# Modulation column sums: transposes through one or both `tps` banks and a Vector-engine reduction replace the ones-matmuls, with a new schedule of sums and takes

A Trainium2 kernel in raw Bass, reviewed for correctness before it was run.

## The reference

~~~python
import math
import jax, jax.numpy as jnp
from jax import lax
import numpy as np
D_MODEL = 2048
BATCH = 1
SEQ = 256
DEPTH = 2
D_MIX = D_MODEL
HEAD_DIM = 128
N_HEADS_A = 8
N_HEADS_B = 8
D_A = N_HEADS_A * HEAD_DIM
D_B = N_HEADS_B * HEAD_DIM
IDX_HEADS = 16
IDX_DIM = 64
TOPK_MAX = 256
Q_BLOCK = 128
RET_CHUNK = 128
N_BUCKETS = 32
MAX_EXACT = 16
MAX_DISTANCE = 128
ROPE_BASE = 10000.0
EPS = 1e-6
IN_SIZES = (D_A, HEAD_DIM, HEAD_DIM, D_A, IDX_HEADS * IDX_DIM, IDX_DIM, IDX_HEADS, D_B, D_B, D_B, D_B)
N_IN = 2 * D_A + 2 * HEAD_DIM + IDX_HEADS * IDX_DIM + IDX_DIM + IDX_HEADS + 4 * D_B
def rmsnorm(x, g):
    xf = x.astype(jnp.float32)
    y = xf * lax.rsqrt(jnp.mean(xf * xf, axis=-1, keepdims=True) + EPS)
    return (y * g.astype(jnp.float32)).astype(x.dtype)
def head_groupnorm(x, g):
    xf = x.astype(jnp.float32)
    mu = jnp.mean(xf, axis=-1, keepdims=True)
    var = jnp.mean(jnp.square(xf - mu), axis=-1, keepdims=True)
    y = (xf - mu) * lax.rsqrt(var + EPS)
    B, S, H, D = x.shape
    return (y.reshape(B, S, H * D) * g.astype(jnp.float32)).astype(x.dtype)
def rotary(x, pos):
    half = x.shape[-1] // 2
    inv = ROPE_BASE ** (-jnp.arange(half, dtype=jnp.float32) / half)
    ang = pos.astype(jnp.float32)[..., None] * inv
    cos = jnp.cos(ang)[:, :, None, :]
    sin = jnp.sin(ang)[:, :, None, :]
    xf = x.astype(jnp.float32)
    x1, x2 = xf[..., :half], xf[..., half:]
    return jnp.concatenate([x1 * cos - x2 * sin, x1 * sin + x2 * cos], axis=-1).astype(x.dtype)
def t5_bucket(rel):
    rel = jnp.maximum(rel, 0)
    relf = jnp.maximum(rel, 1).astype(jnp.float32)
    large = MAX_EXACT + (jnp.log(relf / MAX_EXACT) / math.log(MAX_DISTANCE / MAX_EXACT)
                         * (N_BUCKETS - MAX_EXACT)).astype(jnp.int32)
    large = jnp.minimum(large, N_BUCKETS - 1)
    return jnp.where(rel < MAX_EXACT, rel, large)
def sparse_attention(q, k, v, q_idx, k_idx, w_idx, pos, rel_bias):
    B, S, H, Dh = q.shape
    n_blk = S // Q_BLOCK
    top_k = min(TOPK_MAX, S // 4)
    scale = HEAD_DIM ** -0.5
    key_pos = jnp.arange(S)
    def block(xs):
        qb, qib, wb, pb, start = xs
        t = start + jnp.arange(Q_BLOCK)
        dots = jnp.einsum('bqhd,bsd->bqhs', qib, k_idx).astype(jnp.float32)
        I = jnp.einsum('bqh,bqhs->bqs', wb.astype(jnp.float32), jax.nn.relu(dots))
        causal = key_pos[None, :] <= t[:, None]
        I = jnp.where(causal[None], I, -jnp.inf)
        _, sel = lax.top_k(I, top_k)
        valid = sel <= t[None, :, None]
        ks = jax.vmap(lambda kb, ib: kb[ib])(k, sel)
        vs = jax.vmap(lambda vb, ib: vb[ib])(v, sel)
        ps = jax.vmap(lambda pb_, ib: pb_[ib])(pos, sel)
        bias = rel_bias[t5_bucket(pb[:, :, None] - ps)]
        bias = jnp.moveaxis(bias, -1, 2).astype(jnp.float32)
        logits = jnp.einsum('bqhd,bqkd->bqhk', qb, ks).astype(jnp.float32) * scale + bias
        logits = jnp.where(valid[:, :, None, :], logits, -jnp.inf)
        p = jax.nn.softmax(logits, axis=-1).astype(v.dtype)
        return jnp.einsum('bqhk,bqkd->bqhd', p, vs)
    def to_blocks(a):
        return a.reshape((B, n_blk, Q_BLOCK) + a.shape[2:]).swapaxes(0, 1)
    xs = (to_blocks(q), to_blocks(q_idx), to_blocks(w_idx), to_blocks(pos),
          jnp.arange(n_blk) * Q_BLOCK)
    out = lax.map(block, xs)
    return out.swapaxes(0, 1).reshape(B, S, H, Dh)
def retention(q, k, v):
    B, S, H, D = q.shape
    C = RET_CHUNK
    nC = S // C
    log_g = jnp.log1p(-jnp.exp2(-5.0 - jnp.arange(H, dtype=jnp.float32)))
    i = jnp.arange(C, dtype=jnp.float32)
    diff = i[:, None] - i[None, :]
    dmask = jnp.where(diff >= 0, jnp.exp(log_g[:, None, None] * jnp.maximum(diff, 0.0)), 0.0)
    qc = q.astype(jnp.float32).reshape(B, nC, C, H, D)
    kc = k.astype(jnp.float32).reshape(B, nC, C, H, D)
    vc = v.astype(jnp.float32).reshape(B, nC, C, H, D)
    s_in = jnp.einsum('bnihd,bnjhd->bnhij', qc, kc) * dmask
    intra = jnp.einsum('bnhij,bnjhd->bnihd', s_in, vc)
    zeta = jnp.exp(log_g[None, :] * (C - 1.0 - i)[:, None])
    u = jnp.einsum('bnjhd,bnjhe->bnhde', kc * zeta[None, None, :, :, None], vc)
    g_chunk = jnp.exp(log_g * C)[None, :, None, None]
    def step(R, u_n):
        return g_chunk * R + u_n, R
    _, R_prev = lax.scan(step, jnp.zeros((B, H, D, D), jnp.float32), u.swapaxes(0, 1))
    R_prev = R_prev.swapaxes(0, 1)
    xi = jnp.exp(log_g[None, :] * (i + 1.0)[:, None])
    cross = jnp.einsum('bnihd,bnhde->bnihe', qc, R_prev) * xi[None, None, :, :, None]
    return (intra + cross).reshape(B, S, H, D)
def first_inputs(seed: int = 0) -> dict:
    key = jax.random.key(seed)
    ks = jax.random.split(key, 12)
    f32 = jnp.float32
    x = jax.random.normal(ks[0], (BATCH, SEQ, D_MODEL), f32)
    c = jax.random.normal(ks[1], (BATCH, D_MODEL), f32)
    positions = jnp.broadcast_to(jnp.arange(SEQ, dtype=jnp.int32)[None, :], (BATCH, SEQ))
    rel_bias = 0.5 * jax.random.normal(ks[2], (N_BUCKETS, N_HEADS_A), f32)
    norm_gain = 1.0 + 0.05 * jax.random.normal(ks[3], (DEPTH, D_MODEL), f32)
    w_mod = 0.5 * D_MODEL ** -0.5 * jax.random.normal(ks[4], (DEPTH, D_MODEL, 3 * D_MODEL), f32)
    b_mod = 0.02 * jax.random.normal(ks[5], (DEPTH, 3 * D_MODEL), f32)
    w_in = D_MODEL ** -0.5 * jax.random.normal(ks[6], (DEPTH, D_MODEL, N_IN), f32)
    q_norm_gain = 1.0 + 0.05 * jax.random.normal(ks[7], (DEPTH, HEAD_DIM), f32)
    k_norm_gain = 1.0 + 0.05 * jax.random.normal(ks[8], (DEPTH, HEAD_DIM), f32)
    ret_norm_gain = 1.0 + 0.05 * jax.random.normal(ks[9], (DEPTH, D_B), f32)
    w_out = D_MIX ** -0.5 * jax.random.normal(ks[10], (DEPTH, D_MIX, D_MODEL), f32)
    return {"x": x, "c": c, "positions": positions, "rel_bias": rel_bias,
            "norm_gain": norm_gain, "w_mod": w_mod, "b_mod": b_mod, "w_in": w_in,
            "q_norm_gain": q_norm_gain, "k_norm_gain": k_norm_gain,
            "ret_norm_gain": ret_norm_gain, "w_out": w_out}
def first_block(x, c, positions, rel_bias, norm_gain, w_mod, b_mod, w_in,
              q_norm_gain, k_norm_gain, ret_norm_gain, w_out):
    B, S, _ = x.shape
    split_points = [int(p) for p in np.cumsum(IN_SIZES)[:-1]]
    c_act = jax.nn.silu(c)
    for l in range(DEPTH):
        mod = c_act @ w_mod[l] + b_mod[l]
        shift, scale, gate = jnp.split(mod, 3, axis=-1)
        h = rmsnorm(x, norm_gain[l]) * (1.0 + scale[:, None, :]) + shift[:, None, :]
        proj = h @ w_in[l]
        q_a, k_a, v_a, g_a, q_i, k_i, w_i, q_b, k_b, v_b, g_b = jnp.split(proj, split_points, axis=-1)
        q_a = rmsnorm(q_a.reshape(B, S, N_HEADS_A, HEAD_DIM), q_norm_gain[l])
        k_a = rmsnorm(k_a, k_norm_gain[l])
        att = sparse_attention(q_a, k_a, v_a, q_i.reshape(B, S, IDX_HEADS, IDX_DIM), k_i, w_i,
                               positions, rel_bias)
        y_a = att.reshape(B, S, D_A) * jax.nn.silu(g_a)
        q_b = rotary(q_b.reshape(B, S, N_HEADS_B, HEAD_DIM), positions)
        k_b = rotary(k_b.reshape(B, S, N_HEADS_B, HEAD_DIM), positions) * (HEAD_DIM ** -0.5)
        ret = retention(q_b, k_b, v_b.reshape(B, S, N_HEADS_B, HEAD_DIM))
        y_b = head_groupnorm(ret, ret_norm_gain[l]).astype(x.dtype) * jax.nn.silu(g_b)
        y = jnp.concatenate([y_a, y_b], axis=-1) @ w_out[l]
        x = x + gate[:, None, :] * y
    return x
DEPTH_2 = 1
PLE_DIM = 256
D_CONV = D_MODEL // 2
CONV_K = 3
D_REC = D_MODEL // 2
HG_HEAD_DIM = 128
HG_HEADS = D_REC // HG_HEAD_DIM
HG_VDIM = D_REC // HG_HEADS
CHUNK = 64
LB_FLOOR = 1e-30
IN_SPLITS = [D_CONV, D_CONV, D_CONV, D_CONV,
             D_REC, D_REC, D_REC, D_REC,
             D_MODEL, D_MODEL]
IN_COLS = sum(IN_SPLITS)
def rmsnorm_2(x, g):
    xf = x.astype(jnp.float32)
    y = xf * lax.rsqrt(jnp.mean(xf * xf, axis=-1, keepdims=True) + EPS)
    return (y * g.astype(jnp.float32)).astype(x.dtype)
def causal_dwconv3(u, w):
    up = jnp.pad(u, ((0, 0), (CONV_K - 1, 0), (0, 0)))
    s = u.shape[1]
    return up[:, 0:s] * w[0] + up[:, 1:s + 1] * w[1] + up[:, 2:s + 2] * w[2]
def hgrn2_chunked(q, k, v, log_f):
    bn, sn, h, kd = q.shape
    vd = v.shape[-1]
    n = sn // CHUNK
    def to_chunks(t):
        return t.reshape(bn, n, CHUNK, h, t.shape[-1]).transpose(1, 0, 3, 2, 4)
    qc, kc, vc, fc = to_chunks(q), to_chunks(k), to_chunks(v), to_chunks(log_f)
    causal = jnp.tril(jnp.ones((CHUNK, CHUNK), dtype=bool))[:, :, None]
    causal_f = causal.astype(jnp.float32)
    def step(state, inp):
        qn, kn, vn, fn = inp
        b = jnp.cumsum(fn, axis=2)
        inter = jnp.einsum('bhtk,bhkv->bhtv', qn * jnp.exp(b), state)
        diff = b[:, :, :, None, :] - b[:, :, None, :, :]
        decay = jnp.exp(jnp.where(causal, diff, 0.0)) * causal_f
        a = jnp.einsum('bhtk,bhtsk,bhsk->bhts', qn, decay, kn)
        o = inter + jnp.einsum('bhts,bhsv->bhtv', a, vn)
        b_last = b[:, :, -1:, :]
        state = (jnp.exp(b_last[:, :, 0, :])[..., None] * state
                 + jnp.einsum('bhsk,bhsv->bhkv', kn * jnp.exp(b_last - b), vn))
        return state, o
    s0 = jnp.zeros((bn, h, kd, vd), jnp.float32)
    _, o = lax.scan(step, s0, (qc, kc, vc, fc))
    return o.transpose(1, 0, 3, 2, 4).reshape(bn, sn, h, vd)
def second_inputs(seed: int = 0) -> dict:
    key = jax.random.key(seed)
    ks = jax.random.split(key, 16)
    f32 = jnp.float32
    nrm = lambda k, shp: jax.random.normal(k, shp, f32)
    return {
        "x": nrm(ks[0], (BATCH, SEQ, D_MODEL)),
        "p": nrm(ks[1], (DEPTH_2, BATCH, SEQ, PLE_DIM)),
        "norm_mix_g": 1.0 + 0.02 * nrm(ks[2], (DEPTH_2, D_MODEL)),
        "w_in": nrm(ks[3], (DEPTH_2, D_MODEL, IN_COLS)) * D_MODEL ** -0.5,
        "conv_w": nrm(ks[4], (DEPTH_2, CONV_K, D_CONV)) * CONV_K ** -0.5,
        "lb_param": 0.1 * nrm(ks[5], (DEPTH_2, D_REC)),
        "hg_norm_g": 1.0 + 0.02 * nrm(ks[6], (DEPTH_2, D_REC)),
        "w_a_out": nrm(ks[7], (DEPTH_2, D_CONV, D_MODEL)) * D_CONV ** -0.5,
        "w_b_out": nrm(ks[8], (DEPTH_2, D_REC, D_MODEL)) * D_REC ** -0.5,
        "w_o": nrm(ks[9], (DEPTH_2, D_MODEL, D_MODEL)) * D_MODEL ** -0.5,
        "ple_norm_g": 1.0 + 0.02 * nrm(ks[10], (DEPTH_2, D_MODEL)),
        "w_ple_gate": nrm(ks[11], (DEPTH_2, D_MODEL, D_MODEL)) * D_MODEL ** -0.5,
        "w_ple_proj": nrm(ks[12], (DEPTH_2, PLE_DIM, D_MODEL)) * PLE_DIM ** -0.5,
        "final_norm_g": 1.0 + 0.02 * nrm(ks[13], (D_MODEL,)),
    }
def second_block(x, p, norm_mix_g, w_in, conv_w, lb_param, hg_norm_g, w_a_out, w_b_out,
              w_o, ple_norm_g, w_ple_gate, w_ple_proj, final_norm_g):
    dt = x.dtype
    bn, sn, _ = x.shape
    lb_sm = jax.nn.softmax(lb_param.astype(jnp.float32), axis=0)
    lb_all = jnp.cumsum(lb_sm, axis=0) - lb_sm[0]
    split_idx = [int(s) for s in np.cumsum(IN_SPLITS)[:-1]]
    for i in range(DEPTH_2):
        h = rmsnorm_2(x, norm_mix_g[i])
        u = h @ w_in[i]
        c_g, b_g, xa, za, q, fl, iv, og, ga, gb = jnp.split(u, split_idx, axis=-1)
        ya = b_g * causal_dwconv3(c_g * xa, conv_w[i]) * jax.nn.silu(za)
        lb = jnp.clip(lb_all[i], 0.0, 1.0 - 1e-6)
        flf = fl.astype(jnp.float32)
        log_f = jnp.logaddexp(jnp.log(jnp.maximum(lb, LB_FLOOR)),
                              jnp.log1p(-lb) + jax.nn.log_sigmoid(flf))
        kk = (1.0 - lb) * jax.nn.sigmoid(-flf)
        hshape = (bn, sn, HG_HEADS, HG_HEAD_DIM)
        o = hgrn2_chunked(jax.nn.silu(q.astype(jnp.float32)).reshape(hshape),
                          kk.reshape(hshape),
                          iv.astype(jnp.float32).reshape(bn, sn, HG_HEADS, HG_VDIM),
                          log_f.reshape(hshape))
        o = o * lax.rsqrt(jnp.mean(o * o, axis=-1, keepdims=True) + EPS)
        o = o.reshape(bn, sn, D_REC) * hg_norm_g[i].astype(jnp.float32)
        yb = o.astype(dt) * jax.nn.silu(og)
        m = jax.nn.sigmoid(ga) * (ya @ w_a_out[i]) + jax.nn.sigmoid(gb) * (yb @ w_b_out[i])
        x = x + m @ w_o[i]
        gate = jax.nn.sigmoid(rmsnorm_2(x, ple_norm_g[i]) @ w_ple_gate[i])
        x = x + gate * (p[i] @ w_ple_proj[i])
    return rmsnorm_2(x, final_norm_g)
def setup_inputs(seed=0):
    out = dict(first_inputs(seed))
    for name, value in second_inputs(seed + 1).items():
        if name != "x":
            out[name + "_2"] = value
    return out
def reference(
    x, c, positions, rel_bias, norm_gain, w_mod, b_mod, w_in, q_norm_gain, k_norm_gain,
    ret_norm_gain, w_out, p_2, norm_mix_g_2, w_in_2, conv_w_2, lb_param_2, hg_norm_g_2,
    w_a_out_2, w_b_out_2, w_o_2, ple_norm_g_2, w_ple_gate_2, w_ple_proj_2, final_norm_g_2,
):
    x = first_block(
        x, c, positions, rel_bias, norm_gain, w_mod, b_mod, w_in, q_norm_gain, k_norm_gain,
        ret_norm_gain, w_out,
    )
    return second_block(
        x, p_2, norm_mix_g_2, w_in_2, conv_w_2, lb_param_2, hg_norm_g_2, w_a_out_2, w_b_out_2,
        w_o_2, ple_norm_g_2, w_ple_gate_2, w_ple_proj_2, final_norm_g_2,
    )
_drawn_inputs = setup_inputs
def setup_inputs(seed=0):
    import zlib
    import numpy as np
    out = dict(_drawn_inputs(seed))
    spreads = {}
    factors = {'q_norm_gain': 8.0,
     'k_norm_gain': 8.0,
     'ret_norm_gain': 4.968,
     'norm_mix_g_2': 4.236,
     'hg_norm_g_2': 64.0,
     'ple_norm_g_2': 64.0,
     'final_norm_g_2': 7.743,
     'p_2': 8.0,
     'w_ple_gate_2': 8.0,
     'w_ple_proj_2': 8.0}
    for name, (base, spread) in spreads.items():
        noise = np.random.default_rng([zlib.crc32(name.encode()), seed]).standard_normal(out[name].shape)
        drawn = base * np.exp(spread * noise) if base else spread * noise
        out[name] = __import__('jax').numpy.asarray(drawn.astype(out[name].dtype))
    for name, factor in factors.items():
        out[name] = (out[name] * factor).astype(out[name].dtype)
    return out
~~~

## The kernel before

This version passed the check below.

Parts that the change does not touch are left out, as marked.

~~~python
from contextlib import ExitStack, contextmanager
import math
import numpy as np
import concourse.bass as bass
from concourse import mybir
F32 = mybir.dt.float32
F32R = mybir.dt.float32r
BF16 = mybir.dt.bfloat16
I32 = mybir.dt.int32
U8 = mybir.dt.uint8
ALU = mybir.AluOpType
ACT = mybir.ActivationFunctionType
AX = mybir.AxisListType.X
ds = bass.ds
P = 128
D = 2048
S = 256
M = S // P
KT = D // P
DEPTH = 2
HD = 128
NH = 8
DA = NH * HD
IH, ID = 16, 64
TOPK = min(256, S // 4)
NB = 32
EXACT, MAXD = 16, 128
EPS = 1e-6
SCALE = HD ** -0.5
CH = 512
QA = 0
KA = QA + DA
VA = KA + HD
GA = VA + HD
QI = GA + DA
KI = QI + IH * ID
WI = KI + ID
QB = WI + IH
KB = QB + DA
VB = KB + DA
GB = VB + DA
N_IN = GB + DA
NCH = N_IN // CH
TAIL = N_IN - NCH * CH
IN2 = 6 * D
C_ID = 0
C_MASK = C_ID + P
C_INV = C_MASK + 2 * P
C_QG = C_INV + HD // 2
C_KG = C_QG + M * NH
C_NB = C_KG + M * NH
C_EPS = C_NB + 1
C_HPI = C_EPS + 1
C_PW = C_HPI + 1
C_SEL = C_PW + 2
C_TH = C_SEL + 2
C_N = C_TH + NB - EXACT - 1
# ... lines 58 to 64 left out
LEVELS = 7
KPG = P // NB
CHUNKS = [6, 5, 4, 3, 2, 1, 0, 7, 8, 9, 10, 11, 12, 13]
FULL = (1, 3, 5, 7)
PIECES = [{3: FULL, 4: FULL, 5: FULL, 6: (1, 3), 7: (7,), 8: FULL, 9: FULL, 10: FULL, 11: FULL, 12: (1, 5, 7), 13: (3, 7),
           15: (1, 3), 16: FULL, 17: FULL, 18: (1, 3)},
          {1: (3, 7), 2: (1, 3, 7), 3: (1, 3, 7), 4: (1, 5), 5: (1, 5), 6: (1, 3), 8: (1, 3)}]
FRONT = 3
SLOTS = 8 + FRONT
MOD_AT = (0, 2, 3, 5, 6, 7, 9, 10)
W_AT = (1, 4, 8)
RAW = 4
SPL = 4
TURNS = {p + 1: p for p in range(8)}
MOD_AFTER = {2: 2, 6: 3, 9: 4, 12: 5, 16: 6, 20: 7}
LAYER = NCH + 1 + 4 + 4
# ... lines 81 to 129 left out
def build(nc, x, c, positions, rel_bias, norm_gain, w_mod, b_mod, w_in, q_norm_gain, k_norm_gain, ret_norm_gain,
# ... lines 131 to 133 left out
    with ctx:
        def sb(name, shape, dt=F32):
            return ctx.enter_context(nc.sbuf_tensor(name, shape, dt))
        def sem(name):
            return ctx.enter_context(nc.semaphore(name))
# ... lines 139 to 223 left out
        yp = scr[:, 4096:6144].rearrange("p (k t) -> p k t", t=S)
        def level_views(dst, src, levels_of=range(LEVELS)):
            for n in levels_of:
                h = 64 >> n
# ... lines 228 to 236 left out
        acc = ctx.enter_context(nc.psum_tensor("acc", [P, 2, M, CH], F32))
        tps = ctx.enter_context(nc.psum_tensor("tps", [P, 2, CH], F32))
        sps = ctx.enter_context(nc.psum_tensor("sps", [P, 2, CH], F32))
# ... lines 240 to 243 left out
        gates = nc.dram_tensor("gates", (DEPTH * KT, P), F32, kind="Internal").ap()
        embedded = nc.dram_tensor("embedded", (S, D), F32, kind="Internal").ap()
# ... lines 246 to 414 left out
        REC, GATES = 4096, 8192
        W2_PARTS = [(REC, 2), (REC + 1024, 4), (REC + 3072, 2), (GATES, 8)]
        CG, BG, XA, ZA = 0, 1024, 2048, 3072
        CONV_PAIRS = [(CG, BG), (XA, ZA), (CG + CH, XA + CH), (BG + CH, ZA + CH)]
        def slots_of_chunks():
            plan, item, piece = [{}, {}], 0, 8 * 4
            for l in range(DEPTH):
                for k in range(0 if l else FRONT, NCH + 5):
                    rows, mods = [], {}
                    for j in range(4):
                        rows.append(item % RAW)
                        item += 1
                        if 2 * j + 1 in PIECES[l].get(k, ()):
                            mods[2 * j + 1] = piece // 8, piece % 8, item % RAW
                            item, piece = item + 1, piece + 1
                    plan[l][k] = rows, mods
                assert item % RAW == 0 and piece % 8 == 0
            return plan
        PLAN = slots_of_chunks()
        SUM_AT, TAKE_AT = {}, {}
        for l in range(DEPTH):
            for k in range(0 if l else FRONT, NCH + 5):
                for x, (n, q, slot) in PLAN[l][k][1].items():
                    if q == 7:
                        SUM_AT[n], TAKE_AT[n] = (l, k, 7), (l, k + 1, 3)
                        if 8 <= k < 11:
                            at = k if x == 1 else k + 1
                            SUM_AT[n], TAKE_AT[n] = (l, at, 1), (l, at, 5)
                        if k == 11:
                            SUM_AT[n], TAKE_AT[n] = (l, k + 1, 2), (l, k + 1, 6)
                        if (l, k) == (0, 12):
                            SUM_AT[n], TAKE_AT[n] = (l, k, 2), (l, k, 6)
                        if k == 13:
                            SUM_AT[n], TAKE_AT[n] = (l, k + 2, 7), (l, k + 3, 3)
                        if k == 18:
                            SUM_AT[n], TAKE_AT[n] = (l, k, 5), None
        SUMS, TAKES = ({v: n for n, v in d.items() if v} for d in (SUM_AT, TAKE_AT))
        def home(n):
            return (macc_h if n in (5, 6, 7, 11) else macc)[:, n % 2, :, :]
        block = ctx.enter_context(nc.Block())
        @block.sync
        def _(sp):
            free = Seen(sp, raw_read)
            def slot_free(t):
                if t >= RAW:
                    modulation, count = first_slots[t - RAW]
                    if modulation:
                        sp.wait_ge(mod_read, count)
                    else:
                        sp.wait_ge(raw_read, count)
            def mod_pair(i, j):
                slot = mod_t(i, j) % RAW
                slot_free(mod_t(i, j))
                for b in range(2):
                    sp.dma_start(raw[:, slot, :, :].rearrange("p (k a) n -> p k a n", a=2)[:, :, b, :],
# ... lines 470 to 478 left out
            sp.dma_start(xres[:, :, :], x_rows).then_inc(s_x, 16)
            sp.dma_start(vcol[0:96, 0:P], b_mod.rearrange("l (k p) -> (l k) p", p=P)).then_inc(s_vec, 16)
            sp.dma_start(vcol[96:128, 0:P], norm_gain.rearrange("l (k p) -> (l k) p", p=P)).then_inc(s_vec, 16)
            for name, ap in (("norm_mix_g_2", norm_mix_g_2), ("hg_norm_g_2", hg_norm_g_2), ("ple_norm_g_2", ple_norm_g_2),
                             ("lb_param_2", lb_param_2), ("ret_norm_gain", ret_norm_gain),
# ... lines 484 to 487 left out
            for j in range(2, RAW):
                mod_pair(0, j)
            def pieces(src, col, n, width=CH, kts=4):
                for j in range(RAW):
                    sp.wait_ge(raw_read, free.next(2))
                    sp.dma_start(raw[:, j, 0:kts, 0:width], src(j, col, width)).then_inc(raw_landed[j], 16)
            def land_pair(slot, src):
                sp.wait_ge(raw_read, free.next(2))
                sp.dma_start(raw[:, slot, :, :].rearrange("p (k a) n -> p k (a n)", a=2), src).then_inc(raw_landed[slot], 16)
            def land(slot, src, width=CH):
                sp.wait_ge(raw_read, free.next(2))
                sp.dma_start(raw[:, slot, :, 0:width], src).then_inc(raw_landed[slot], 16)
            def first_weights(i, g):
                slot = w_t(i, g) % RAW
# ... lines 502 to 554 left out
        def _(pe):
# ... lines 556 to 564 left out
            def layer_pair(p):
# ... lines 566 to 569 left out
                for e in range(2):
                    for m in range(M):
                        o, col = e * S + m * P, (2 * p + e) * P
                        tr = pe.transpose(tps[:, p % 2, o:o + P], xl[:, m, col:col + P], ident)
                    tr.then_inc(turned, 1)
            def layer_ready(x):
                if x < 6:
                    layer_pair(x + 2)
                if x < 8:
                    t_lo.skip(2)
                    pe.wait_ge(turn_lo, t_lo.ahead(2))
            def gemm(turns, halves, group, width=CH, side=None, side_per=None, at=None,
                     ready=None, reads=1, by_rows=False):
                assert turns == 1 or not at
                base = taken.n % 2
                def last_by_rows(n):
                    buf = (n // group + base) % 2
                    for m in range(M):
                        for x, (slot, kts) in enumerate(halves[n:]):
# ... lines 589 to 597 left out
                            if m == 1:
                                mm.then_inc(split_used, 1)
                        if m == 0:
                            mm.then_inc(first_rows, 1)
                def body(t, first):
                    for x, (slot, kts) in enumerate(halves):
# ... lines 604 to 609 left out
                            ready(x)
                        if x % group == 0:
                            pe.wait_ge(acc_taken, taken.next())
                        pe.wait_ge(raw_read, lo.next(reads))
                        for u, kt in enumerate(kts):
                            for m in range(M):
                                hi_m, lo_m = (a[:, kt, m * P:(m + 1) * P] for a in (ht_hi, ht_lo))
                                start, stop = x % group == 0 and u == 0, x % group == group - 1 and u == len(kts) - 1
                                o = acc[:, buf, m, 0:width]
                                pe.matmul(o, hi_m, w_hi[:, slot, u, 0:width], start=start, stop=False)
                                pe.matmul(o, hi_m, w_lo[:, slot, u, 0:width], start=False, stop=False)
                                mm = pe.matmul(o, lo_m, w_hi[:, slot, u, 0:width], start=False, stop=stop)
                        mm.then_inc(split_used, 1)
                        if at:
                            l, k = at[0], at[1] + x // 8
                            if x % 8 in PLAN[l][k][1]:
                                lo.skip(2)
                            if (l, k, x % 8) in SUMS:
                                n = SUMS[l, k, x % 8]
                                if 8 <= k < 12:
                                    pe.wait_ge(qt_ready, qtr.ahead(2))
                                if k == 12:
                                    pe.wait_ge(rqt_ready, rq.ahead(2))
                                mod_sums(home(n))
                        if side:
                            side(t, x, first)
                per = {taken: len(halves) // group, lo: len(halves)}
                if turns == 1:
                    body(0, True)
                elif side:
                    body(0, True)
                    with loop(pe, turns - 1, {**per, **(side_per or {})}) as i:
                        body(i + 1, False)
                else:
                    with loop(pe, turns, per) as i:
                        body(i, False)
            def chunk_halves(n):
                return [(h % SPL, (2 * h, 2 * h + 1)) for h in range(8)] * n
            early = [0]
            def early_pair(p, source, wait):
                if p == 0:
                    early[0] = t_lo.n
                wait(p)
                for e in range(2):
                    pe.wait_ge(turn_lo, t_lo.ahead(0))
                    for m in range(M):
                        o = e * S + m * P
                        tr = pe.transpose(tps[:, p % 2, o:o + P], source(2 * p + e, m), ident)
                tr.then_inc(turned, 2)
                t_lo.skip(2)
            def early_side(at, source, wait):
                def side(t, x, first):
                    if at < x <= at + 6:
                        early_pair(x - at - 1, source, wait)
                return side
            def late_side(source, wait):
                def side(t, x, first):
                    if x == 3 or x == 4:
                        early_pair(x + 3, source, wait)
                return side
            def early_ready(x):
                if x < 8:
                    pe.wait_ge(turn_lo, early[0] + 2 * x + 4)
            def x_columns(k, m):
                return xres[:, m, k * P:(k + 1) * P]
            pe.wait_ge(s_const, 16)
            pe.wait_ge(s_c, 16)
            pe.transpose(tps[:, 0, P:P + KT], xn[0:KT, 0, 0, :], ident[0:KT, 0:KT]).then_inc(vec_turned, 1)
            m_taken = Seen(pe, mod_taken)
            m_ready = Seen(pe, mod_ready)
            def mod_sums(src):
                pe.wait_ge(mod_taken, m_taken.next())
                m_taken.skip(1)
                pe.wait_ge(mod_ready, m_ready.next())
                for e in range(2):
                    for j in range(4):
                        mm = pe.matmul(tps[:, 1, 4 * e + j:4 * e + j + 1], src[:, e, j * P:(j + 1) * P], ones,
                                       start=True, stop=True)
                mm.then_inc(mod_summed, 2)
            def spread_keys(n):
                if n >= 4:
                    pe.wait_ge(onehot_ready, n - 3)
                w, g0 = (S, 2 * n) if n < 16 else (P, 4 * (n - 16))
                b_t = bucket_b[:, 0:S] if n < 16 else bucket_b[:, S:S + P]
                for e in range(CH // w):
                    at = P * (g0 + e)
                    mm = pe.matmul(key_cols(n)[:, e * w:(e + 1) * w], key_pick[:, at:at + P], b_t, start=True, stop=True)
                mm.then_inc(keys_spread, 1)
            def look_up(n):
                if n % 4 == 0 and n >= 8:
                    pe.wait_ge(bias_ready, n // 4 - 1)
                pe.wait_ge(onehot_ready, n + 1)
                w = S if n < 16 else P
                for e in range(CH // w):
                    for m in range(w // P):
                        c = (n % 4 * (CH // w) + e) * KPG * NH + m * S
                        for b in range(3):
                            mm = pe.matmul(bias_cols(n)[:, c:c + KPG * NH], onehot[:, n % 4, e * w + m * P:e * w + (m + 1) * P],
                                           rb_parts[:, b, :], start=b == 0, stop=b == 2)
                mm.then_inc(onehot_used, 1)
            def mod_slot(i, j):
                t = mod_t(i, j)
                if j == 0:
                    pe.wait_ge(mod_taken, 1 + 2 * i)
                pe.wait_ge(raw_landed[t % RAW], landed_start(t))
                for u in range(2):
                    c_col = v2("c", 2 * j + u).broadcast_to([P, 32])
                    for b in range(2):
                        g = 32 * (2 * b + u)
                        mm = pe.matmul(tps[g:g + 32, 1, :], c_col, raw[:, t % RAW, 2 * u + b, :], start=j == 0, stop=j == 7)
                mm.then_inc(mod_read, 1)
            def mod_slots(i, first, count):
                for j in range(first, first + count):
                    mod_slot(i, j)
            def pair_sums():
                m_taken.skip(2)
                pe.wait_ge(mod_ready, m_ready.next())
                for j in range(4):
                    mm = pe.matmul(tps[:, 1, 2 * j:2 * j + 2], mrows[:, j * P:(j + 1) * P], picks, start=True, stop=True)
                mm.then_inc(mod_summed, 2)
            def turn_rows(k):
                pe.wait_ge(xs_ready, M * (k // 4 + 1))
                if k:
                    pe.wait_ge(xt_ready, k // 2)
                for e in range(2):
                    for m in range(M):
                        o = e * S + m * P
                        tr = pe.transpose(tps[:, 0, o:o + P], xs[:, m, (k + e) * P:(k + e + 1) * P], ident)
                tr.then_inc(xt_turned, 1)
            def quarter_half(i, g, h):
                if g == 0:
                    t_lo.skip(2)
                    pe.wait_ge(turn_lo, t_lo.ahead(2))
                pe.wait_ge(raw_read, lo.next())
                slot = (2 * FRONT * i + 2 * g + h) % SPL
                for u in range(2):
                    kt = 4 * i + 2 * h + u
                    for m in range(M):
# ... lines 748 to 751 left out
                        mm = pe.matmul(o, lo_m, w_hi[:, slot, u, :], start=False, stop=kt == KT - 1)
                mm.then_inc(split_used, 1)
            pe.wait_ge(pick_ready, 1)
            for j in range(NB - EXACT - 1):
# ... lines 756 to 766 left out
            for j in range(24):
# ... lines 768 to 772 left out
                if j == 14:
                    pe.wait_ge(s_vec, 16 * 10)
                    pe.transpose(tps[:, 0, 0:P], vcol[:, 0:P], ident)
                    pe.transpose(tps[:, 0, P:P + NV2], xn[0:NV2, 0, 0, :], ident[0:NV2, 0:NV2]).then_inc(vec_turned, 1)
                if j == 18:
                    pe.wait_ge(vec_ready, 2)
# ... lines 779 to 810 left out
            def index_queries(g):
                for b in range(2):
                    for m in range(M):
                        o = QI + (2 * g + b) * P
                        tr = pe.transpose(tps[:, 0, b * S + m * P:b * S + (m + 1) * P], proj[:, m, o:o + P], ident)
                tr.then_inc(qi_turned, 1)
            def index_dots(b):
                for e in range(2):
# ... lines 819 to 823 left out
            def index_start(t, x, first):
                if x == 12:
                    pe.wait_ge(acc_taken, taken.ahead(1))
                    pe.wait_ge(k_ready, kr.next())
                    for m in range(M):
                        tr = pe.transpose(tps[:, 0, m * P:(m + 1) * P], xn[:, 0, m, :], ident)
                    tr.then_inc(k_turned, 1)
                if x == 14:
                    pe.wait_ge(kt_ready, ktt.next())
                    index_queries(0)
            def index(t, x, first):
                if x % 2 == 0:
                    k = x // 2
                    if k % 2 == 0:
                        pe.wait_ge(qit_ready, qit.next())
                    index_dots(k % 2)
                    if k % 2 and k < 7:
                        index_queries(k // 2 + 1)
            def gate_columns(l):
                pe.wait_ge(mod_taken, 1 + 12 * (l + 1))
                pe.transpose(tps[0:KT, 0, 0:P], modc[:, l * 48 + 32:l * 48 + 48], ident).then_inc(gate_turned, 1)
            def gate_and_keys(l, x):
                if x == 10:
                    pe.wait_ge(k_ready, kr.next())
                    for m in range(M):
                        tr = pe.transpose(tps[:, 0, S + m * P:S + (m + 1) * P], xn[:, 1, m, :], ident)
                    tr.then_inc(k_turned, 1)
            def heads(t, x, first):
                if first and x == 0:
                    pe.wait_ge(kt_ready, ktt.next())
                    pe.wait_ge(mod_taken, m_taken.ahead(1))
                if x % 8 == 5:
                    pe.wait_ge(mod_taken, m_taken.ahead(1))
                if t == 2 and x == 3:
                    gate_columns(l)
                if t == 2 and x == 5:
                    pe.wait_ge(gate_rows, gt.next())
                for b in range(2):
                    if x % 8 == 0:
                        pe.wait_ge(qn_ready, qn.next())
                        for m in range(M):
                            tr = pe.transpose(tps[:, b, m * P:(m + 1) * P], xn[:, b, m, :], ident)
                        tr.then_inc(qn_turned, 1)
                    if x % 8 == 2:
                        pe.wait_ge(qt_ready, qtr.next())
# ... lines 869 to 872 left out
                    if x % 8 == 5:
                        pe.wait_ge(probs_ready, prb.next())
                        for n in range(3):
                            tr = pe.transpose(tps[:, b, n * P:(n + 1) * P], lg[:, b, n * P:(n + 1) * P], ident)
                        tr.then_inc(probs_turned, 1)
                    if x % 8 == 7:
                        pe.wait_ge(pt_ready, ptr.next())
# ... lines 880 to 884 left out
            def retention(l, u):
# ... lines 886 to 896 left out
                if u < 16 and n == 0:
                    pe.wait_ge(mod_taken, m_taken.ahead(1))
                for b in range(2):
                    h = 2 * p + b
                    if u < 16 and n == 0:
                        pe.wait_ge(rot_done, rd.next())
                        for w, col in enumerate((QB, KB)):
                            for m in range(M):
                                tr = pe.transpose(tps[:, b, w * S + m * P:w * S + (m + 1) * P],
                                                  proj[:, m, col + h * HD:col + (h + 1) * HD], ident)
                        tr.then_inc(rqk_turned, 1)
                    if u < 16 and n == 2:
                        if p == 0:
                            pe.wait_ge(y_ready, yr.ahead(2))
                        pe.wait_ge(rqt_ready, rq.next())
                        pe.wait_ge(ret_taken, rt.next())
# ... lines 913 to 915 left out
            def gated_outputs(l):
                def wait(p):
                    if p == 0:
                        pe.wait_ge(y_ready, yr.ahead(2))
                    if p >= NH // 2:
                        pe.wait_ge(yg_ready, NH // 2 * (l - 1) + p + 1)
# ... lines 922 to 931 left out
            def embedding_turned(t, x, first):
                if x == 11:
                    pe.wait_ge(p_landed, 16)
                    for k in range(2):
                        for m in range(M):
                            o = k * S + m * P
                            tr = pe.transpose(tps[:, 0, o:o + P], p_in[:, m, k * P:(k + 1) * P], ident)
                    tr.then_inc(p_turned, 1)
            def next_layer(t, x, first):
                if x == 2:
                    pe.wait_ge(mod_taken, m_taken.ahead(1))
                    layer_pair(0)
                    layer_pair(1)
            for l in range(DEPTH):
                if l:
                    pe.wait_ge(mod_taken, m_taken.ahead(1))
                    gemm(1, chunk_halves(2), 8, at=(l, 0), ready=layer_ready)
                if l:
# ... lines 950 to 972 left out
            def hgrn_scores(w):
# ... lines 974 to 989 left out
                for lv in range(3):
                    h = 64 >> lv
                    for m, c0 in enumerate(at):
                        for s0 in range(0, P, 2 * h):
                            for s in range(s0, s0 + h, 32):
                                n, t = min(h, 32), slice(s0 + h, s0 + 2 * h)
                                mm = pe.matmul(region[m][0][s:s + n, t], wk[:, lv, c0 + s:c0 + s + n],
                                               wk[:, lv, c0 + t.start:c0 + t.stop], start=True, stop=True)
                mm.then_inc(hg_a, 1)
            def hgrn_out(g):
                pe.wait_ge(hg_at, hat_r.next())
# ... lines 1001 to 1005 left out
            def hgrn(t, x, first):
                g, n, c = 2 * t + x // 8, x % 8, x // 8
                begin = first and x < 8
                if n == 1:
                    pe.wait_ge(hg_in, hin.next())
                    for b in range(2):
                        for m in range(M):
                            tr = pe.transpose(tps[:, 0, b * S + m * P:b * S + (m + 1) * P], xn[:, b, m, :], ident)
                    tr.then_inc(hg_turned, 1)
                if n == 4 and not begin:
                    pe.wait_ge(hg_sig, hsig.next())
# ... lines 1017 to 1025 left out
            def conv_turn(b, u=True, gate=True):
                pe.wait_ge(cv_in, cin.next())
                pe.wait_ge(cv_y, cy.next())
                for m in range(M):
                    if u:
                        tr = pe.transpose(tps[:, b, m * P:(m + 1) * P], xn[:, b, m, :], ident)
                    if gate:
                        tr = pe.transpose(tps[:, b, S + m * P:S + (m + 1) * P], lgc[:, b, m, :], ident)
                tr.then_inc(cv_turned, 1)
            def conv_first(t, x, first):
                if x in (2, 5, 8, 11):
                    conv_turn((x - 2) // 3 % 2)
            def conv_second(t, x, first):
                if x in (2, 3, 5, 6):
                    conv_turn((2, 3, 5, 6).index(x) % 2, gate=False)
                if 10 <= x < 14:
                    if x == 10:
                        pe.wait_ge(hg_y, 1 + NH)
                    for b in range(2):
                        col = 3072 + (2 * (x - 10) + b) * P
                        pe.wait_ge(cv_y, cy.ahead(1 + b))
                        pe.wait_ge(turn_lo, t_lo.next())
                        for m in range(M):
                            tr = pe.transpose(tps[:, b, m * P:(m + 1) * P], proj[:, m, col:col + P], ident)
                        tr.then_inc(turned, 1)
            def outputs_ready(x):
                if x < 4:
                    pe.wait_ge(turn_lo, t_lo.ahead(2) - 6 + 2 * x)
                else:
                    pe.wait_ge(ya_lo, 2 * x - 6)
# ... lines 1056 to 1609 left out
        def _(dve):
# ... lines 1611 to 1626 left out
            def split(turns, nh, group, width=CH, halves=2, evac=None, side=None, side_per=None, at=None,
# ... lines 1628 to 1634 left out
                def body(t, first):
                    for x in range(nh):
# ... lines 1637 to 1639 left out
                            rows, mods = PLAN[here[0]][here[1]]
                            j = rows[x % 8 // 2]
                        pair = turning.get(x) if turning and first else None
                        if pair in (1, 5, 7):
                            layer_scaled(pair, scales)
                        dve.wait_ge(hi_ready, hi.next())
                        dve.tensor_tensor(w_lo[:, x % SPL, :, 0:width],
                                          raw[:, j, 2 * (x % halves):2 * (x % halves) + 2, 0:width],
                                          w_hi[:, x % SPL, :, 0:width].bitcast(F32), ALU.subtract)\
                           .then_inc(raw_read, 2 // halves)
                        own.skip(2 // halves)
                        if pair is not None:
                            if pair == 3:
                                layer_scaled(pair, scales)
                            layer_low(pair)
                        if x % halves == 0:
                            m_land[j].skip(16)
                        if at and here in TAKES:
                            mod_take(TAKES[here])
                        if at and x % 8 in mods:
                            n, q, slot = mods[x % 8]
                            mod_piece(n, q, slot)
                        if evac and x % group == min(3, group - 1) and not (first and x < group):
                            g = x // group - 1
                            take(t * gb + g, (g + base) % 2)
                        if first and prior and x == prior_at:
                            last, n, size = prior
                            dve.wait_ge(split_used, results.next(size))
                            last(n, 1 - base)
                        if side:
                            side(t, x, first)
                body(0, True)
                if turns > 1:
                    per = {hi: nh, results: nh if evac else 0, **(side_per or {})}
                    if evac in owners:
                        per.update(owners[evac])
                    per.update({s: 16 * nh // (RAW * halves) for s in m_land})
# ... lines 1677 to 1743 left out
            own = Seen(dve, raw_read, 8)
            def mod_piece(n, q, slot):
                to = home(n)
                if q == 0:
                    dve.wait_ge(mod_summed, max(2 + 8, 2 * n))
                dve.wait_ge(raw_landed[slot], m_land[slot].next(16))
                for u in range(2):
                    src, c_col = raw[:, slot, 2 * u:2 * u + 2, :], v2("c", 2 * q + u)
                    if q == 0 and u == 0:
                        r = dve.tensor_scalar(to, src, c_col, None, ALU.mult)
                    else:
                        dve.wait_ge(raw_read, own.ahead(0))
                        r = dve.scalar_tensor_tensor(to, src, c_col, to, ALU.mult, ALU.add)
                    r.then_inc(raw_read, 1)
                    own.skip(1)
                if q == 7:
                    dve.wait_ge(raw_read, own.ahead(0))
                    dve.sem_inc(mod_ready, 1)
            def mod_take(n):
                dve.wait_ge(mod_summed, m_sum.next(2))
                dve.tensor_tensor(modc[:, 8 * n:8 * n + 8], tps[:, 1, 0:8], vcol[:, V1["b_mod"][0] + 8 * n:V1["b_mod"][0] + 8 * n + 8],
                                  ALU.add).then_inc(mod_taken, 2)
            root, accs = Seen(dve, root_ready), Seen(dve, acc_taken, 2)
            sqr = Seen(dve, squares_ready)
            def row_sum():
                dve.wait_ge(squares_ready, sqr.next(8))
                dve.tensor_reduce(st[:, 0:2], st[:, 56:64].rearrange("p (m g) -> p m g", m=M), AX, ALU.add)\
                   .then_inc(row_summed, 1)
            def row_inverse():
                dve.wait_ge(root_ready, root.next())
                dve.reciprocal(st[:, 22:24], st[:, 2:4]).then_inc(rstd_ready, 1)
            def row_scale():
                row_sum()
                row_inverse()
            def row_steps(x):
                if x == 9:
                    row_sum()
                if x == 10:
                    row_inverse()
            def angles():
# ... lines 1784 to 1808 left out
            def columns(i):
                at = slice(4 * i, 4 * i + 4)
                dve.wait_ge(mod_summed, m_sum.next(2))
                dve.tensor_tensor(modc_pairs[:, :, at], tps[:, 1, 0:8].rearrange("p (k a) -> p a k", a=2), b_pairs[:, :, at],
                                  ALU.add).then_inc(mod_taken, 2)
                dve.wait_ge(mod_taken, 1 + 2 * (i + 1))
                dve.scalar_tensor_tensor(acol[:, at], modc[:, KT + 4 * i:KT + 4 * i + 4], 1.0,
                                         v1("norm_gain", 4 * i, 4), ALU.add, ALU.mult).then_inc(columns_ready, 1)
            def rows_out(i):
                dve.wait_ge(mod_summed, m_free.next(2))
                dve.wait_ge(mod_read, 8 * (i + 1))
                dve.tensor_copy(mrows, tps[:, 1, :]).then_inc(mod_ready, 1)
            def tiles_low(k):
                dve.wait_ge(turn_hi, t_hi.next(2))
# ... lines 1823 to 1863 left out
                    for h in range(2):
                        if i or g or h:
                            low_halves(i, g, h)
            results.skip(8 * FRONT)
            groups[0] += FRONT
            rl, sc, lbr, prb, ho = (Seen(dve, s) for s in (relu_ready, scores_ready, lb_ready, probs_ready, heads_out))
            du, rsr, rtk, rrt = Seen(dve, dots_used, 1), Seen(dve, rs_ready), Seen(dve, ret_taken, 2), Seen(dve, ret_root)
            gar, mbr = Seen(dve, ga_ready), Seen(dve, idx_causal)
            mbd = Seen(dve, mb_ready)
            mtk = Seen(dve, mod_taken, 1)
            mtk.skip(8)
            def gains_of_layer(l):
                dve.wait_ge(mod_taken, mtk.next(12))
                dve.scalar_tensor_tensor(acol[:, l * KT:(l + 1) * KT], modc[:, l * 48 + KT:l * 48 + 2 * KT], 1.0,
                                         v1("norm_gain", l * KT, KT), ALU.add, ALU.mult).then_inc(scale_ready, 1)
                dve.wait_ge(scale_ready, l)
            def gains_of_second(t, x, first):
                if x == 1:
                    mod_take(9)
                    gains_of_layer(1)
            def rows_by_scale(c):
                if c == 0:
                    dve.wait_ge(rstd_ready, 4)
                dve.tensor_scalar(xl[:, 1, c * CH:(c + 1) * CH], xres[:, 1, c * CH:(c + 1) * CH], st[:, 23:24], None,
                                  ALU.mult).then_inc(rows_scaled[1], 1)
            def layer_rows(t, x, first):
                if first and x < 2:
                    rows_by_scale(2 + x)
            for l in range(DEPTH):
                if l:
                    split(1, 4, 1, halves=1, side=gains_of_second, prior=(last_rows, 3, 8), prior_at=2)
                    row_scale()
                    rows_by_scale(0)
                    rows_by_scale(1)
                def index_sum(k):
                    for e in range(2):
                        dve.wait_ge(relu_ready, rl.next())
# ... lines 1901 to 1917 left out
                def norms_and_selection(t, x, first):
                    if x == 0 or x == 2:
                        index_sum(6 + x // 2)
                    if x == 2:
                        dve.wait_ge(dots_used, du.ahead(1))
                        dve.sem_inc(idx_ready, 1)
                    if x == 4:
# ... lines 1925 to 2057 left out
                def embedding_tiles(t, x, first):
                    if x == 15:
                        dve.wait_ge(p_hi, 1)
                        dve.tensor_tensor(pt_lo, tps[:, 0, :].rearrange("p (k t) -> p k t", t=S), pt_hi.bitcast(F32),
                                          ALU.subtract).then_inc(p_lo, 1)
# ... lines 2063 to 2397 left out
_INS = ["x", "c", "positions", "rel_bias", "norm_gain", "w_mod", "b_mod", "w_in", "q_norm_gain", "k_norm_gain",
        "ret_norm_gain", "w_out", "p_2", "norm_mix_g_2", "w_in_2", "conv_w_2", "lb_param_2", "hg_norm_g_2",
        "w_a_out_2", "w_b_out_2", "w_o_2", "ple_norm_g_2", "w_ple_gate_2", "w_ple_proj_2", "final_norm_g_2"]
def kernel(**inputs):
# ... lines 2402 to 2406 left out
    for name, a in [(n, np.ascontiguousarray(inputs[n])) for n in _INS] + [("consts", consts), ("levels", levels)]:
        arrays["in_" + name] = a
        args.append(nc.dram_tensor("in_" + name, a.shape, mybir.dt.from_np(a.dtype), kind="ExternalInput").ap())
    out = nc.dram_tensor("out_0", (1, S, D), F32, kind="ExternalOutput").ap()
# ... lines 2411 to 2414 left out
~~~

## The change

The modulation partial products in `macc`/`macc_h` were summed over partitions by tiny matmuls against `ones`. The change has TensorE transpose each 128×128 block into `tps` and lets VectorE reduce along the free dimension and add `b_mod`. Where both transpose banks are idle, all eight blocks go at once. Elsewhere the two halves pass one after the other through bank 1, with `SUMS`, `TAKES` and the semaphore steps rewritten to match.

~~~diff
--- before.py
+++ after.py
@@ -430,26 +430,23 @@
                     plan[l][k] = rows, mods
                 assert item % RAW == 0 and piece % 8 == 0
             return plan
         PLAN = slots_of_chunks()
-        SUM_AT, TAKE_AT = {}, {}
+        SUMS, TAKES = {}, {}
         for l in range(DEPTH):
             for k in range(0 if l else FRONT, NCH + 5):
                 for x, (n, q, slot) in PLAN[l][k][1].items():
                     if q == 7:
-                        SUM_AT[n], TAKE_AT[n] = (l, k, 7), (l, k + 1, 3)
                         if 8 <= k < 11:
                             at = k if x == 1 else k + 1
-                            SUM_AT[n], TAKE_AT[n] = (l, at, 1), (l, at, 5)
-                        if k == 11:
-                            SUM_AT[n], TAKE_AT[n] = (l, k + 1, 2), (l, k + 1, 6)
-                        if (l, k) == (0, 12):
-                            SUM_AT[n], TAKE_AT[n] = (l, k, 2), (l, k, 6)
-                        if k == 13:
-                            SUM_AT[n], TAKE_AT[n] = (l, k + 2, 7), (l, k + 3, 3)
-                        if k == 18:
-                            SUM_AT[n], TAKE_AT[n] = (l, k, 5), None
-        SUMS, TAKES = ({v: n for n, v in d.items() if v} for d in (SUM_AT, TAKE_AT))
+                            SUMS[l, at, 1], TAKES[l, at, 5] = (n, (0, 1)), (n, (0, 1))
+                        elif k == 11 or k == 12:
+                            SUMS[l, 12, 2], TAKES[l, 12, 6] = (n, (0, 1)), (n, (0, 1))
+                        elif k == 18:
+                            SUMS[l, k, 6] = n, (0, 1)
+                        else:
+                            SUMS[l, k, 7], TAKES[l, k + 1, 3] = (n, (0,)), (n, (0,))
+                            SUMS[l, k + 1, 2], TAKES[l, k + 1, 6] = (n, (1,)), (n, (1,))
         def home(n):
             return (macc_h if n in (5, 6, 7, 11) else macc)[:, n % 2, :, :]
         block = ctx.enter_context(nc.Block())
         @block.sync
@@ -624,14 +621,16 @@
                             l, k = at[0], at[1] + x // 8
                             if x % 8 in PLAN[l][k][1]:
                                 lo.skip(2)
                             if (l, k, x % 8) in SUMS:
-                                n = SUMS[l, k, x % 8]
+                                n, parts = SUMS[l, k, x % 8]
                                 if 8 <= k < 12:
                                     pe.wait_ge(qt_ready, qtr.ahead(2))
                                 if k == 12:
                                     pe.wait_ge(rqt_ready, rq.ahead(2))
-                                mod_sums(home(n))
+                                if k == 18:
+                                    pe.wait_ge(p_hi, 1)
+                                mod_columns(home(n), parts)
                         if side:
                             side(t, x, first)
                 per = {taken: len(halves) // group, lo: len(halves)}
                 if turns == 1:
@@ -676,17 +675,18 @@
             pe.wait_ge(s_c, 16)
             pe.transpose(tps[:, 0, P:P + KT], xn[0:KT, 0, 0, :], ident[0:KT, 0:KT]).then_inc(vec_turned, 1)
             m_taken = Seen(pe, mod_taken)
             m_ready = Seen(pe, mod_ready)
-            def mod_sums(src):
+            def mod_columns(src, parts):
                 pe.wait_ge(mod_taken, m_taken.next())
-                m_taken.skip(1)
-                pe.wait_ge(mod_ready, m_ready.next())
-                for e in range(2):
+                m_taken.skip(len(parts) - 1)
+                if 0 in parts:
+                    pe.wait_ge(mod_ready, m_ready.next())
+                for e in parts:
+                    b = e if len(parts) == 2 else 1
                     for j in range(4):
-                        mm = pe.matmul(tps[:, 1, 4 * e + j:4 * e + j + 1], src[:, e, j * P:(j + 1) * P], ones,
-                                       start=True, stop=True)
-                mm.then_inc(mod_summed, 2)
+                        tr = pe.transpose(tps[:, b, j * P:(j + 1) * P], src[:, e, j * P:(j + 1) * P], ident)
+                tr.then_inc(mod_summed, len(parts))
             def spread_keys(n):
                 if n >= 4:
                     pe.wait_ge(onehot_ready, n - 3)
                 w, g0 = (S, 2 * n) if n < 16 else (P, 4 * (n - 16))
@@ -840,8 +840,9 @@
                     if k % 2 and k < 7:
                         index_queries(k // 2 + 1)
             def gate_columns(l):
                 pe.wait_ge(mod_taken, 1 + 12 * (l + 1))
+                pe.wait_ge(mod_taken, m_taken.ahead(1))
                 pe.transpose(tps[0:KT, 0, 0:P], modc[:, l * 48 + 32:l * 48 + 48], ident).then_inc(gate_turned, 1)
             def gate_and_keys(l, x):
                 if x == 10:
                     pe.wait_ge(k_ready, kr.next())
@@ -1654,9 +1655,9 @@
                             layer_low(pair)
                         if x % halves == 0:
                             m_land[j].skip(16)
                         if at and here in TAKES:
-                            mod_take(TAKES[here])
+                            mod_take(*TAKES[here])
                         if at and x % 8 in mods:
                             n, q, slot = mods[x % 8]
                             mod_piece(n, q, slot)
                         if evac and x % group == min(3, group - 1) and not (first and x < group):
@@ -1758,12 +1759,15 @@
                     own.skip(1)
                 if q == 7:
                     dve.wait_ge(raw_read, own.ahead(0))
                     dve.sem_inc(mod_ready, 1)
-            def mod_take(n):
-                dve.wait_ge(mod_summed, m_sum.next(2))
-                dve.tensor_tensor(modc[:, 8 * n:8 * n + 8], tps[:, 1, 0:8], vcol[:, V1["b_mod"][0] + 8 * n:V1["b_mod"][0] + 8 * n + 8],
-                                  ALU.add).then_inc(mod_taken, 2)
+            def mod_take(n, parts):
+                dve.wait_ge(mod_summed, m_sum.next(len(parts)))
+                at = slice(8 * n + 4 * parts[0], 8 * n + 4 * (parts[-1] + 1))
+                src = tps[:, :, :] if len(parts) == 2 else tps[:, 1:2, :]
+                link(dve.tensor_reduce(modc[:, at], src.rearrange("p b (j q) -> p (b j) q", q=P), AX, ALU.add))
+                dve.tensor_tensor(modc[:, at], modc[:, at], v1("b_mod", at.start, at.stop - at.start), ALU.add)\
+                   .then_inc(mod_taken, len(parts))
             root, accs = Seen(dve, root_ready), Seen(dve, acc_taken, 2)
             sqr = Seen(dve, squares_ready)
             def row_sum():
                 dve.wait_ge(squares_ready, sqr.next(8))
@@ -1878,9 +1882,9 @@
                                          v1("norm_gain", l * KT, KT), ALU.add, ALU.mult).then_inc(scale_ready, 1)
                 dve.wait_ge(scale_ready, l)
             def gains_of_second(t, x, first):
                 if x == 1:
-                    mod_take(9)
+                    mod_take(9, (0, 1))
                     gains_of_layer(1)
             def rows_by_scale(c):
                 if c == 0:
                     dve.wait_ge(rstd_ready, 4)
~~~

## The check

The check is the build for the chip, then a run in the instruction-level simulator with its race detector on. The run must end, and the outputs must be finite and agree with the reference within bounds. The ways it can end:

A. it passes
B. a data race: two accesses to the same memory (SBUF, PSUM or DRAM) that nothing orders, a PSUM bank conflict among them
C. a semaphore race: a wait that different increments can meet, or an increment or clear that is not ordered with a wait and can change what the wait sees
D. deadlock or hang: instructions wait on each other for ever, whether the build finds the cycle, the simulator stops, or the run times out
E. NaN or inf turns up in an output or on the way
F. wrong values: finite, but they differ from the reference by more than the check allows
G. a read of memory that was never written or still holds another tile's data, or an access out of bounds
H. the build refuses the kernel: no space, an operand or instruction that the hardware rules do not allow, or a check of the builder such as low-precision accumulation
I. the chip stops the program with an error

## The review, before the run

**Schedule.** Expanding `PIECES`, the last piece (`q == 7`) of each group falls here:
- Layer 0: n=4 at (k,x) = (4,7), n=5 (8,1), n=6 (10,1), n=7 (12,1), n=8 (16,3), n=9 (18,3).
- Layer 1: n=10 at (3,7), n=11 (8,3).

Halves are summed separately at (4,7)/(5,2), (16,7)/(17,2) and, in layer 1, (3,7)/(4,2). Both parts go together at (8,1), (10,1), (12,2), (18,6) and, in layer 1, (9,1). No dictionary key collides, and PE and DVE visit the groups in the same order.

**Counts.** `m_taken.n` is 2n before group n.
- A joint sum waits for 2n+1 and leaves 2n+2.
- Split sums wait for 2n+1, then 2n+2, which is part 0's take.
- `mod_summed` and `mod_taken` still gain 2 per group, so `max(2 + 8, 2 * n)`, `1 + 12 * (l + 1)` and `mtk.next(12)` keep their meaning.
- `mod_ready` is consumed once, under `if 0 in parts`.

**Deadlock.** PE at (5,2) waits for DVE's take at (5,3). That needs slot 3, which PE released at (4,7), so it can proceed. `gate_columns` at t=2, x=3 now waits for the take at (10,5), which needs only PE's (10,1). This closes if the gate rows are evacuated at x≥5 in the other streams. Consumers generally sit four halves later, but that code is not shown.

**Arithmetic.** `out[i, p] = src[p, j*P+i]`, so reducing the last axis gives the old column sum. `(b j)` merges because CH = 4·P. The reduction and the in-place bias add are separated by `link`, whose body is not shown. fp32 accuracy is fine.

**Banks in the heads and retention.** `qtr.ahead(2)` and `rq.ahead(2)` cover both values of b, so both banks are drained before the transposes. The x%8==5 wait, the retention n==0 wait and the new gate wait protect the result until DVE takes it. Index work visibly uses only bank 0, so split sums in bank 1 are safe. Late output pair 7 has left bank 1 by `early_ready` at x=7.

**Least trusted: bank 0 at (0,18,6).** Formerly n=9 touched only eight columns of bank 1. Now `b = e` for two parts, so part 0 overwrites all of bank 0.

Bank 0 also carries the embedding input. `embedding_turned` transposes `p_in` into `tps[:, 0, ...]` at x==11. It has two readers: the producer of `p_hi`, and DVE in `embedding_tiles` at x==15, which waits for `p_hi` and then subtracts from `tps[:, 0, :]` before raising `p_lo`. The new guard is `pe.wait_ge(p_hi, 1)`, which covers only the first reader.

The gemm call is not shown, so x must be placed. If the output projection runs as two 16-half gemms, x==11 is (18,3) and x==15 is (18,7). PE's other waits at (18,6) are:
- `mod_taken` from the take at (17,6);
- `mod_ready` from DVE's (18,3);
- `raw_read` for half (18,6).

All of these precede DVE's (18,7) subtraction in DVE order. Nothing then orders PE's bank 0 write after DVE's read. DVE probably reads first in time, but no happens-before edge exists. Waiting on `p_lo` would supply one.

If the projection is one 32-half gemm, the embedding sits at (16,3)/(16,7). DVE's read then precedes `mod_ready` and the code is safe, but the `p_hi` wait is redundant. `prior=(last_rows, 3, 8)` leans towards one gemm. The guard itself, the shift of the sum from x=5 to x=6, and a DVE slot free of pieces at (18,7) lean towards the embedding being close by.

The PSUM page of the Trainium skill says two engines must not meet in one bank × quadrant, so this would be a bank conflict as well as a write-after-read hazard.

**Smaller doubts.** Part 1 of `macc` is now read three halves later, so a region aliasing it early in chunk 5 would matter. None is visible.

A 0.37, B 0.46, C 0.02, D 0.06, E 0.01, F 0.03, G 0.01, H 0.04, I 0.00.
Forecast: B.

## The result

The version failed with a data race.

~~~text
PsumBankConflict: PSUM bank conflict (core 0): PE WRITE(tps) and the earlier DVE READ(tps) both use PSUM bank 4, partitions 0-31, and nothing orders them: the earlier instruction is DVE instruction #603 and engine PE is only synchronized with DVE instructions through #601. Two engines may not access one 2048-byte PSUM bank within the same 32-partition quadrant at the same time, reads included and whether or not their bytes overlap (here partitions 0-127 on DVE and 0-127 on PE): the bank is one single-ported RAM per partition and the hardware does not arbitrate. On trn2 the NEFF runs to completion and NRT reports TRAINIUM_NC_ERROR_TYPE_PSUM_COLLISION (NRT_EXEC_COMPLETED_WITH_ERR, code 1004), a colliding read can return corrupted data and a colliding Activation or DVE write is mostly dropped; measured for every pairing of a PE write, an Activation read or write and a DVE read or write in one block, clean across quadrants and across banks. Order the two with a semaphore wait, or put them on different banks. (neuron-cc's scheduler fences such pairs, in a pass concourse does not run; Tile serializes the accesses to each PSUM bank.)
Prior Instruction I-14109 : DVE TensorTensor wait:S[p_hi]>=1 out=[dt.float32r@ht_lo_set+1024:[[4096, 128], [1, 512]]] in=[dt.float32@tps_set:[[1024, 128], [1, 512]], dt.float32@ht_hi_set+1024:[[4096, 128], [1, 512]]] op=AluOpType.subtract  update:S[p_lo]++1
Current Instruction I-4072 :  PE Matmult wait:S[mod_ready]>=10 out=[dt.float32@tps_set:[[1024, 128], [1, 128]]] in=[dt.float32@kst_set:[[502, 128], [1, 128]], dt.float32@scr_set+4096:[[6144, 128], [1, 128]]] start_tensor_calc=True stop_tensor_calc=True is_transpose=True tile_size=(128, 128) tile_position=(0, 0) 
~~~

## The repair

A later version passed the same check. Against the failing version:

~~~diff
--- before.py
+++ after.py
@@ -622,19 +622,19 @@
                             if x % 8 in PLAN[l][k][1]:
                                 lo.skip(2)
                             if (l, k, x % 8) in SUMS:
                                 n, parts = SUMS[l, k, x % 8]
                                 if 8 <= k < 12:
                                     pe.wait_ge(qt_ready, qtr.ahead(2))
                                 if k == 12:
                                     pe.wait_ge(rqt_ready, rq.ahead(2))
                                 if k == 18:
-                                    pe.wait_ge(p_hi, 1)
+                                    pe.wait_ge(p_lo, 1)
                                 mod_columns(home(n), parts)
                         if side:
                             side(t, x, first)
                 per = {taken: len(halves) // group, lo: len(halves)}
                 if turns == 1:
                     body(0, True)
                 elif side:
                     body(0, True)
                     with loop(pe, turns - 1, {**per, **(side_per or {})}) as i:
~~~

## Why

The fault is the new guard for group n=9. `SUMS[l, k, 6] = n, (0, 1)` places its sum at chunk 18, half 6 of layer 0, and the guard there is `pe.wait_ge(p_hi, 1)`.

In `mod_columns`, `b = e if len(parts) == 2 else 1` now sends part 0 into bank 0 of `tps`. The old `mod_sums` wrote only `tps[:, 1, 4 * e + j:4 * e + j + 1]`, so it never touched that bank.

The message can be matched to the code by counting:
- `acc` is `[P, 2, M, CH]` in fp32, which is four banks, 0 to 3. Bank 4 is therefore `tps[:, 0]`.
- The PE instruction is a transpose into the first 128 columns of `tps`, which is part 0, j=0. Its wait is `mod_ready` ≥ 10: four increments come from the first four pairs, then one each for n=4 to n=9. So it is the n=9 sum.
- The DVE instruction waits for `p_hi`, reads 512 columns of `tps`, subtracts and raises `p_lo`. That is the subtraction in `embedding_tiles` at `x == 15`.

The order of events is as follows. PE transposes `p_in` into bank 0 at `x == 11`. Once `p_hi` is raised, two things are free to go: DVE's read for `pt_lo`, and PE's new transposes. One increment releases both and orders neither against the other.

PE's remaining waits reach DVE only at earlier points. At (18,6) they are `mod_taken` from the take at (17,6), `mod_ready` from the end of n=9's last piece at (18,3), and `raw_read` for the halves so far. The message agrees: PE is synchronized with DVE through #601, and the read is #603.

That also settles where the embedding lies. DVE's (18,3) increment satisfies the `mod_ready` wait, so an embedding read before it would have been ordered. The read therefore comes later, which fits `x == 15` being (18,7).

The repair replaces `p_hi` with `p_lo` in that one line. `p_lo` is raised by the subtraction itself through `.then_inc(p_lo, 1)`, so it marks the end of the last shown read of the embedding input in bank 0. DVE waits for `p_hi` before that read, so the wait for the `p_hi` producer is implied. This is a real ordering edge and a cure, not a way of quieting the checker.

PE at half 6 now waits for DVE one half later. The passing run shows that this does not deadlock. PE has raised `split_used` for the current half by then, since `mm.then_inc(split_used, 1)` stands before the sum.

Nothing else differs between the failing and passing versions. The rest of the change stands unaltered in the version that passed: the new `SUMS`/`TAKES` tables, the split halves in bank 1, the reduction in `mod_take` and the extra `mod_taken` wait in `gate_columns`.

Not settled: which instruction #601 is, which engine raises `p_hi`, and whether any value was actually spoiled. The checker stopped on the missing order, not on a wrong number.

## On a chip

Yes, it could: the PSUM page of the Trainium skill says that a PE write meeting a VectorE read in one bank and quadrant raises `PSUM_COLLISION` (status 1004) and that the colliding read mostly returns wrong data. By the code, PE running ahead would also overwrite the turned `p_in` before `pt_lo` is formed. Whether the two would overlap in time on a chip was not run.

## The review in hindsight

The review was right in letter, place and cure. The deciding step was to list every reader of bank 0 once `b = e` had brought part 0 there, and to note that the guard "covers only the first reader". It then checked that PE's other waits at (18,6) all meet DVE increments made before the subtraction, and it named `p_lo` as the missing edge.

The main open point was where the embedding lies, because the gemm call was left out. The remark that "`prior=(last_rows, 3, 8)` leans towards one gemm" pointed the wrong way: the run shows the read after DVE's (18,3). The review set stronger evidence against it from the changed lines. A wait on `p_hi` at chunk 18 has a purpose only if the embedding is still using the bank there.

## What to carry to other kernels

When a change moves a result into a PSUM bank that was left alone before, list every reader of what the bank then holds, and check that the new write is ordered after each of them, directly or through a reader that itself waited for the others. A semaphore that releases another engine's read does not by itself guard that read: if the new writer waits for the same increment, that increment orders neither against the other. Bank conflicts count reads as well, and disjoint columns within one bank and 32-partition quadrant do not help, as the PSUM page of the Trainium skill says.
